# A change to a kernel

A Trainium2 kernel in Tile. Each change is traced through the code before it is run; then its result is given, and at the end why.

## The inputs

From the reference program:

~~~python
D_MODEL = 1024
BATCH = 1
SEQ = 1024
DEPTH = 2
CHUNK = 64
CONV_W = 4
D_FF = 4 * D_MODEL
NORM_EPS = 1e-6
L2_EPS = 1e-6
MIX_W = D_MODEL // 2
MIX_OUT = 2 * MIX_W
GDN_HEADS = 4
GDN_DK = MIX_W // GDN_HEADS
GDN_DV = MIX_W // GDN_HEADS
GLA_HEADS = 4
GLA_DK = MIX_W // (2 * GLA_HEADS)
GLA_DV = MIX_W // GLA_HEADS
GLA_GATE_RANK = 16
GLA_TAU = 16.0
GLA_LOG_GATE_MIN = -1.0
SSD_HEADS = 8
SSD_P = MIX_W // SSD_HEADS
SSD_GROUPS = 2
SSD_STATE = 128
RWKV_HEADS = 8
RWKV_DK = MIX_W // RWKV_HEADS
RWKV_W_RANK = 64
RWKV_A_RANK = 64
RWKV_G_RANK = 128
RWKV_GN_EPS = 64e-5
N_EVEN = (DEPTH + 1) // 2
N_ODD = DEPTH // 2
A_QK = GDN_HEADS * GDN_DK
A_V = GDN_HEADS * GDN_DV
A_QKV = 2 * A_QK + A_V
B_QK = GLA_HEADS * GLA_DK
B_V = GLA_HEADS * GLA_DV
EVEN_SPLITS = (A_QKV, A_V, GDN_HEADS, GDN_HEADS, B_QK, B_QK, B_V, B_V, GLA_GATE_RANK)
EVEN_IN = sum(EVEN_SPLITS)
C_X = SSD_HEADS * SSD_P
C_BC = SSD_GROUPS * SSD_STATE
C_XBC = C_X + 2 * C_BC
D_HK = RWKV_HEADS * RWKV_DK
~~~

The reference program's inputs, by name, type and shape:

~~~text
x: float32 [1, 1024, 1024]
norm_mix_w: float32 [2, 1024]
norm_mlp_w: float32 [2, 1024]
mlp_w1: float32 [2, 1024, 4096]
mlp_w2: float32 [2, 4096, 1024]
final_norm_w: float32 [1024]
even_w_in: float32 [1, 1024, 3608]
gdn_conv_w: float32 [1, 4, 1536]
gdn_a_log: float32 [1, 4]
gdn_dt_bias: float32 [1, 4]
gdn_norm_w: float32 [1, 128]
gla_gate_w2: float32 [1, 16, 256]
gla_gate_b: float32 [1, 256]
gla_norm_w: float32 [1, 128]
even_w_out: float32 [1, 1024, 1024]
odd_w_in: float32 [1, 1024, 3336]
ssd_conv_w: float32 [1, 4, 1024]
ssd_conv_b: float32 [1, 1024]
ssd_dt_bias: float32 [1, 8]
ssd_a_log: float32 [1, 8]
ssd_d: float32 [1, 8]
ssd_norm_w: float32 [1, 512]
rwkv_mu: float32 [1, 1792]
rwkv_w0: float32 [1, 512]
rwkv_w2: float32 [1, 64, 512]
rwkv_a0: float32 [1, 512]
rwkv_a2: float32 [1, 64, 512]
rwkv_g2: float32 [1, 128, 512]
rwkv_k_k: float32 [1, 512]
rwkv_k_a: float32 [1, 512]
rwkv_r_k: float32 [1, 8, 64]
rwkv_gn_w: float32 [1, 512]
rwkv_gn_b: float32 [1, 512]
odd_w_out: float32 [1, 1024, 1024]
~~~

## The kernel

This version passes the check below. Parts that the changes do not touch are left out, as marked.

~~~python
from collections import deque
from contextlib import ExitStack, contextmanager
import concourse.bass as bass
import concourse.tile as tile
from concourse import mybir
from concourse.masks import make_identity
FP32 = mybir.dt.float32
F32R = mybir.dt.float32r
BF16 = mybir.dt.bfloat16
AF = mybir.ActivationFunctionType
ALU = mybir.AluOpType
AX = mybir.AxisListType
MULT, ADD, SUB = ALU.mult, ALU.add, ALU.subtract
PSUM = bass.MemoryType.PSUM
DRAM = bass.MemoryType.DRAM
SEQ, D, FF = 1024, 1024, 4096
NT = SEQ // 128
# ... lines 18 to 24 left out
def heads(t, n):
    return t.rearrange("p (h d) -> p h d", h=n)
class Trunk:
    def __init__(self, ctx, tc, io):
        self.tc, self.nc, self.io = tc, tc.nc, io
        pool = lambda name, bufs, **kw: ctx.enter_context(tc.tile_pool(name=name, bufs=bufs, **kw))
        self.const = pool("const", 1)
        self.hn = pool("hn", 4)
# ... lines 33 to 43 left out
        self.tasks, self.pace, self.acc = [], 1, 0
        self.steps = 0
        self.consts()
    def scope(self, ctx, cls, **bufs):
        self.pools[cls] = (ctx.enter_context(self.tc.tile_pool(name="t" + cls, bufs=1)), bufs)
# ... lines 49 to 54 left out
    def urgent(self):
        return self.tc.high_priority(offset=self.tc.cur_priority)
    def name(self, s):
        self.n += 1
        return f"{s}_{self.n}"
    def scratch(self, kind, n, s, dt=FP32, cls=None):
        cls = cls or self.cls
        pool, bufs = self.pools[cls]
        return pool.tile([128, n], dt, tag=kind + cls, name=self.name(s), bufs=bufs[kind])
    def s2(self, s="s", dt=FP32, cls=None):
        return self.scratch("full", 512, s, dt, cls)
    def h2(self, s="h"):
        return self.scratch("half", 256, s)
    def l2(self, s="l"):
# ... lines 69 to 73 left out
    def pd(self):
        return self.psd.tile([128, 512], FP32, tag="pd", name=self.name("pd"))
    def pt(self):
        return self.pst.tile([128, 512], FP32, tag="pt", name=self.name("pt"))
    def pm(self):
        return self.psm.tile([128, 512], FP32, tag="pm", name=self.name("pm"))
# ... lines 80 to 82 left out
        for _ in range(len(self.pend) if n is None else n):
# ... lines 84 to 109 left out
    def dram(self, name, shape):
        return self.dr.tile(shape, FP32, tag=name, name=name)
    def load(self, out, in_, **kw):
        self.nc.sync.dma_start(out=out, in_=in_, **kw)
    store = load
# ... lines 115 to 119 left out
    def act(self, out, in_, func, **kw):
        self.nc.scalar.activation(out=out, in_=in_, func=func, **kw)
    def cp(self, out, in_):
        self.nc.scalar.copy(out=out, in_=in_)
    def vcp(self, out, in_):
        self.nc.vector.tensor_copy(out=out, in_=in_)
    def tt(self, out, a, b, op=MULT, eng=None):
        (eng or self.nc.vector).tensor_tensor(out=out, in0=a, in1=b, op=op)
    def ts(self, out, a, s1, op0, s2=None, op1=None, eng=None):
        kw = {} if op1 is None else {"op1": op1}
        (eng or self.nc.vector).tensor_scalar(out=out, in0=a, scalar1=s1, scalar2=s2, op0=op0, **kw)
    def stt(self, out, a, s, b, op0=MULT, op1=MULT):
        self.nc.vector.scalar_tensor_tensor(out=out, in0=a, scalar=s, in1=b, op0=op0, op1=op1)
# ... lines 133 to 154 left out
    def split(self, hi, lo, src):
        self.cp(hi, src)
        self.tt(lo, src, hi, SUB)
    def piece(self, cols, k0, nk, width, wcol=None):
        st = self.w.tile([128, 560], FP32, tag="wst", name=self.name("wst"), bufs=3)
        v = st[:, 0:nk * width].rearrange("p (k c) -> p k c", k=nk)
        at = 0
        for ap, c0, n in cols:
            self.load(v[:, :, at:at + n], ap[k0 * 128:(k0 + nk) * 128, c0:c0 + n].rearrange("(k p) c -> p k c", p=128))
            at += n
        hi = self.w.tile([128, 560], F32R, tag="whi", name=self.name("whi"))
        lo = self.w.tile([128, 560], F32R, tag="wlo", name=self.name("wlo"))
        with self.urgent():
            if wcol is not None:
                self.tt(v, v, wcol[:, k0:k0 + nk].rearrange("p (k a) -> p k a", a=1).broadcast_to([128, nk, width]), eng=self.nc.gpsimd)
            self.split(hi[:, 0:nk * width], lo[:, 0:nk * width], st[:, 0:nk * width])
        sh = lambda t: t[:, 0:nk * width].rearrange("p (k c) -> p k c", k=nk)
        return sh(hi), sh(lo)
    def feature_tiles(self, W, tiles, hnT, wcol=None):
        w = [[self.piece([(W, c0, 128)], k0, 4, 128, wcol) for k0 in (0, 4)] for c0, _ in tiles]
        for half in range(2):
            hh, hl = hnT[half]
            for pieces, (_, evac) in zip(w, tiles):
                n = len(self.pend)
                ps = self.pd()
                for k in range(8):
                    hi, lo = (t[:, k % 4, :] for t in pieces[k // 4])
# ... lines 182 to 191 left out
    def token_piece(self, cols, width, hnT, evac, halves=(0, 1), mid=None, w=None):
        w = w or self.token_weights(cols, width)
        for half in halves:
# ... lines 195 to 197 left out
            for tt in range(4):
                n = len(self.pend)
                sl = slice(tt * 128, tt * 128 + 128)
                ps = self.pd()[:, 0:width]
                for k in range(8):
                    hi, lo = (t[:, k % 2, :] for t in w[k // 2])
# ... lines 204 to 209 left out
    def hn_half(self):
        return [self.hn.tile([128, 8, 512], F32R, tag="hn", name=self.name("hn")) for _ in range(2)]
    def hn_tiles(self):
        return [self.hn_half() for _ in range(2)]
    def transpose_split(self, halves, dst, t, scale=(None, None), bank=None):
        hh, hl = dst
        sl = slice((t % 4) * 128, (t % 4) * 128 + 128)
        for q in range(2):
# ... lines 218 to 222 left out
            hi, lo, sc = hh[:, 4 * q:4 * q + 4, sl], hl[:, 4 * q:4 * q + 4, sl], scale[q]
# ... lines 224 to 251 left out
    def normed(self, halves, w, share=True, later=None):
        y = [self.s2("y") for _ in range(2)]
        ws = self.halves(w)
        if share:
            self.tt(y[1], halves[1], ws[1], eng=self.nc.gpsimd)
        r = self.rms(halves)
        def scaled():
            self.stt(y[0], halves[0], r, ws[0])
            if share:
                self.act(y[1], y[1], AF.Identity, scale=r)
            else:
                self.stt(y[1], halves[1], r, ws[1])
            return y
        if later is None:
            return scaled()
        self.later(lambda: later(scaled()))
# ... lines 268 to 276 left out
        ps = self.pt()
# ... lines 278 to 286 left out
        keep[key] = k
# ... lines 288 to 294 left out
    def conv_silu2(self, half, ps, cw, ft, keep, bias=None):
        y = self.s2("cy")
        kw = {} if bias is None else {"bias": bias}
        self.act(y, ps, AF.Identity, scale=cw[:, 3, ft:ft + 1], **kw)
# ... lines 299 to 305 left out
        ps = self.pt()
# ... lines 307 to 312 left out
        self.act(th, ps, AF.Tanh, scale=0.5)
# ... lines 314 to 335 left out
    def decay_rows(self, a, n, d_rows):
        w = 8 * n
        fl = lambda t: t.rearrange("p c h -> p (c h)")
        ps = self.pt()
# ... lines 340 to 347 left out
        rows = self.s2("gr")
# ... lines 349 to 355 left out
    def lanes_inverse(self, dN, dU, L, P, eng=None):
# ... lines 357 to 367 left out
    def even_consts(self):
        io, c = self.io, self.const
# ... lines 370 to 392 left out
    def even(self, hnT, d_o, tail):
        nc, io, tc = self.nc, self.io, self.tc
        gp = nc.gpsimd
        W = io["even_w_in"][0]
        with ExitStack() as ctx:
# ... lines 398 to 411 left out
            R = mk(130, name="glaR")
# ... lines 413 to 453 left out
            def gla_gates():
                us, es = [], []
                for q in range(4):
                    pt = self.pt()
# ... lines 458 to 475 left out
            keep = {}
            def qkv_evac(ft):
                kind, h = ft // 4, ft % 4
                def f(half, ps):
# ... lines 480 to 483 left out
                    def turned():
                        pt = self.transpose4(y)
# ... lines 486 to 531 left out
            def gram(c):
                qk = load_qk(c)
                rows = self.l2("gcr")
# ... lines 535 to 555 left out
            def level(c, out):
                U = Ns.pop(c)
# ... lines 558 to 602 left out
            def chain(c, own, out):
                qk = load_qk(c)
                rows = slice(c * 128, c * 128 + 128)
# ... lines 606 to 611 left out
                U, S, gs = own[0], state["S"], (0, 1)
# ... lines 613 to 633 left out
                x2, xd = hd(self.s2("x2")), hd(self.s2("xd"))
# ... lines 635 to 657 left out
            def output(c, qs, x2, A):
                rows = slice(c * 128, c * 128 + 128)
# ... lines 660 to 677 left out
            def grams():
                parts = [gram(c) for c in range(8)]
# ... lines 680 to 685 left out
            def delta():
# ... lines 687 to 696 left out
                for c in range(8):
# ... lines 698 to 701 left out
                    parts = [chains[c], last] + levels[c + 1:c + 2]
# ... lines 703 to 710 left out
            def gla(c):
                rows = slice(c * 128, c * 128 + 128)
# ... lines 713 to 740 left out
                if c < 7:
                    pt = self.pt()[:, 0:256]
# ... lines 743 to 746 left out
                S = gstate["S"]
# ... lines 748 to 782 left out
            def glas():
                parts = [gla(c) for c in range(8)]
# ... lines 785 to 816 left out
            done = {}
# ... lines 818 to 829 left out
    def odd_consts(self):
        nc, io, c = self.nc, self.io, self.const
        gp = nc.gpsimd
# ... lines 833 to 847 left out
        for hh in range(2):
            rs = slice(64 * hh, 64 * hh + 64)
# ... lines 850 to 853 left out
        for rs in (slice(0, 64), slice(64, 128)):
            gp.tensor_tensor(out=self.r_mask[rs, 0:64], in0=self.le[rs, rs], in1=self.ident[rs, rs], op=SUB)
            gp.tensor_copy(out=self.r_mask[rs, 64:128], in_=self.le[rs, rs])
        self.s_nA = self.bc_row(c, io["ssd_a_log"][0], 8, "s_nA")
        self.act(self.s_nA, self.s_nA, AF.Exp)
        self.s_dtb = self.bc_row(c, io["ssd_dt_bias"][0], 8, "s_dtb")
        self.s_dq = self.bc_row(c, io["ssd_d"][0], 8, "s_dq")
        self.ts(self.s_dq, self.s_dq, 0.25, MULT)
    def odd(self, hnT, d_o, tail):
        nc, io, tc = self.nc, self.io, self.tc
        gp = nc.gpsimd
        W = io["odd_w_in"][0]
        with ExitStack() as ctx:
            P = ctx.enter_context(tc.tile_pool(name="odd", bufs=1))
            self.pace = 7
            self.scope(ctx, "c", half=4, lv=6, q=4)
            d_rec = self.dram("d_rec", [4, 2, 128, 8, 4, 128])
            d_v = self.dram("d_rv", [SEQ, 512])
            d_g = self.dram("d_g", [SEQ, 512])
            d_y = self.dram("d_y", [SEQ, 512])
            d_x = self.dram("d_x", [SEQ, 512])
            d_b = self.dram("d_b", [SEQ, 256])
            d_z = self.dram("d_z", [SEQ, 512])
            d_bc = self.dram("d_bc", [8, 128, 2, 2, 128])
            d_ac = self.dram("d_ac", [64, 128])
            d_N = self.dram("d_Nr", [2, 2, 4, 2, 8, 1024])
            d_U = self.dram("d_Ur", [2, 2, 4, 2, 8, 1024])
# ... lines 881 to 887 left out
            keep = {}
            def mixed(y, half, ps, i):
                self.act(y, ps, AF.Identity, scale=omu[:, i:i + 1])
                self.taps(y, ps, self.carry(half, ps, 1, keep, i), [mu[:, 0, i:i + 1]])
                return y
            Q = ExitStack()
            prep = Q.enter_context(tc.tile_pool(name="prep", bufs=1))
# ... lines 895 to 897 left out
            lo, hi = slice(0, 64), slice(64, 128)
            self.load(w2a2[lo], io["rwkv_w2"][0])
            self.load(w2a2[hi], io["rwkv_a2"][0])
            gp.memset(runs, 1.0)
            gp.memset(runs[:, 0:512:64], 0.0)
            pq = lambda s: prep.tile([128, 512], FP32, tag="pq", name=self.name(s), bufs=11)
            sg = [pq("sg") for _ in range(2)]
            g2 = pq("rg2")
            self.load(g2, io["rwkv_g2"][0])
            def wa_evac(half, ps):
                y = mixed(twxa[:, half * 512:half * 512 + 512], half, ps, 12)
                self.act(y[lo], y[lo], AF.Tanh)
            def xg_evac(half, ps):
# ... lines 911 to 913 left out
                def gates():
                    for t in range(4):
                        pg = self.pt()
# ... lines 917 to 920 left out
                        self.store(d_g[r0:r0 + 128], gt)
# ... lines 922 to 925 left out
            rs = lambda o: slice(64 * o, 64 * o + 64)
            def keys_receptance(p):
                g, q = p // 2, p % 2
                ab = lambda s: prep.tile([128, 8, 128], FP32, tag="ab", name=self.name(s), bufs=3)
                v = {}
                def k_evac(half, ps):
# ... lines 932 to 935 left out
                    self.act(sq, kk, AF.Square)
                    cs = slice(half * 512, half * 512 + 512)
                    pu = self.pm() if p < 2 else self.pt()
                    self.mm(pu, w2a2[lo, p * 128:p * 128 + 128], twxa[lo, cs])
                    u = self.s2("u")
                    self.act(u, pu, AF.Tanh, scale=0.5, bias=self.r_w0[:, 0, p:p + 1])
                    self.ts(u, u, 1.0, ADD, eng=gp)
# ... lines 943 to 949 left out
                    def norms():
                        pn = self.pt()
# ... lines 952 to 957 left out
                        self.cp(c8(rx), cols3(rn, 64))
# ... lines 959 to 963 left out
                def r_evac(half, ps):
                    yk, kk, eP, eN = v.pop(half)
                    yr = mixed(pq("yr"), half, ps, p)
                    pa = self.pm() if p < 2 else self.pt()
                    self.mm(pa, w2a2[hi, p * 128:p * 128 + 128], twxa[hi, half * 512:half * 512 + 512])
                    th = pq("th")
                    self.act(th, pa, AF.Tanh, scale=0.5, bias=self.r_a0[:, 0, p:p + 1])
                    def rows():
# ... lines 972 to 974 left out
                        self.stt(ar[:, :, 1:64], k8[:, :, 1:64], -1.0, p8[:, :, 0:63])
                        self.ts(ar[:, :, 0:1], k8[:, :, 0:1], -1.0, MULT)
                        self.store(d_rec[2 * half:2 * half + 2, g, :, q].rearrange("b p c i -> p b (c i)"), ar.rearrange("p (b c) i -> p b (c i)", b=2))
                        self.stt(kk, th, 1.0, kk, ADD, MULT)
                        self.act(th, th, AF.Identity, scale=self.r_kah[:, p:p + 1], bias=self.r_kaq[:, p:p + 1])
                        self.tt(th, th, yk)
                        self.stt(bk[:, :, 0:64], k8, 0.5, n8)
                        self.tt(bk[:, :, 64:128], c8(th), n8)
                        self.tt(th, th, yr, eng=gp)
                        def ends():
                            self.tt(bk, bk, cols3(eC[:, p, half * 8:half * 8 + 8], 128), eng=gp)
# ... lines 986 to 992 left out
                    def grams(ar, bk, j):
                        G = prep.tile([128, 2, 4, 128], FP32, tag="G", name=self.name("G"), bufs=2)
                        pg = [heads(self.pt(), 4) for _ in range(2)]
# ... lines 996 to 1001 left out
                        self.store(d_rec[b, g, :, 4 + 2 * q:6 + 2 * q].rearrange("p o c i -> p (o c i)"), G.rearrange("p o c i -> p (o c i)"))
                        for k in range(2):
                            s = slice(32 * k, 32 * k + 32)
                            self.store(d_N[g, k, b, q].rearrange("x (j i) -> j x i", j=32), G.rearrange("p o c i -> p (o c) i")[s, :, s])
                    def updates(bk):
                        for j in range(2):
                            pu = heads(self.pt(), 4)
                            for i in range(4):
                                self.tr(pu[:, i], bk[:, 4 * j + i, :])
                            bt = heads(self.s2("bt"), 4)
                            self.cp(bt, pu)
                            self.store(d_rec[2 * half + j, g, :, 2 + q], bt)
                    def shares():
                        pb = self.pt()
                        for j in range(4):
                            self.mm(pb[:, 2 * j:2 * j + 2], th[:, j * 128:j * 128 + 128], self.rk2[:, p, :])
                        self.cp(bonus[:, half * 4:half * 4 + 4, 2 * p:2 * p + 2], pb[:, 0:8].rearrange("p (j h) -> p j h", h=2))
                    self.later(lambda: self.later(rows))
                self.feature_tiles(W, [(2056 + p * 128, k_evac), (1544 + p * 128, r_evac)], hnT)
            def values(p):
                def v_evac(half, ps):
                    y = mixed(self.s2("my"), half, ps, 8 + p)
                    def turned():
                        pv = self.transpose4(y)
                        vt = self.s2("vt")
                        self.cp(vt, pv)
                        self.store(d_v[half * 512:half * 512 + 512, p * 128:p * 128 + 128].rearrange("(c p) d -> p c d", p=128),
# ... lines 1029 to 1037 left out
            def xbc_evac(ft):
                def f(half, ps):
                    y = self.conv_silu2(half, ps, self.s_cw, ft, keep, bias=self.s_cb[:, 0, ft:ft + 1])
                    if ft >= 4:
                        kind, gg = (ft - 4) // 2, ft % 2
                        self.store(d_bc[half * 4:half * 4 + 4, :, gg, kind, :].rearrange("c f t -> f c t"), y.rearrange("p (c t) -> p c t", c=4))
                    def turned():
                        pt = self.transpose4(y)
                        xt = self.s2("xt")
                        self.cp(xt, pt)
                        dst = d_x[:, ft * 128:ft * 128 + 128] if ft < 4 else d_b[:, (ft - 4) * 128:(ft - 4) * 128 + 128]
                        self.store(dst[half * 512:half * 512 + 512].rearrange("(c p) d -> p c d", p=128), xt.rearrange("p (c d) -> p c d", c=4))
# ... lines 1050 to 1052 left out
            a, b = slice(0, 32), slice(32, 64)
            h4 = lambda t: heads(t, 4)
            h2 = lambda t: heads(t, 2)
            hds = [(o, q) for o in range(2) for q in range(2)]
            pairs = lambda g: slice(2 * g, 2 * g + 2)
# ... lines 1058 to 1060 left out
            def pre(g, c, out):
                R = heads(self.big(), 8)
                self.load(R, d_rec[c // 4, g, :, :, c % 4])
                G = R[:, 4:8]
                U = G[0:64, :, 0:64]
                for k, s in enumerate((a, b)):
                    self.load(U[s, :, s], d_U[g, k, c // 4].rearrange("q (o c) n -> c (q o) n", o=2)[c % 4].rearrange("h (j i) -> j h i", j=32))
                uv = h4(self.scratch("lv", 256, "uv"))
                self.load(uv[hi], d_v[c * 64:c * 64 + 64, g * 256:g * 256 + 256].rearrange("t (h d) -> t h d", h=4))
                yield
                T, Z = h4(self.scratch("q", 128, "T")), h4(self.scratch("q", 128, "Z"))
                nc.vector.transpose(out=T[a], in_=U[a, :, a])
                yield
                pz = h4(self.pm()[:, 0:128])
                for h in range(4):
                    self.mm(pz[b, h], G[a, h, b], T[a, h])
                self.cp(Z[b], pz[b])
                yield
                pu = h4(self.pm()[:, 0:128])
                for h in range(4):
                    self.mm(pu[a, h], Z[b, h], U[b, h, b])
                self.cp(U[a, :, b], pu[a])
                yield
                pw, w = h4(self.pm()[:, 0:256]), h4(self.scratch("lv", 256, "w"))
                for o, q in hds:
                    self.mm(pw[lo, 2 * q + o], G[hi, 2 * q + o, lo], uv[hi, 2 * q + o])
                self.cp(w[lo], pw[lo])
                out.extend((R[:, 0:2], R[:, 2:4], G, uv, w))
            def chain(g, c, ar, bt, G, uv, w):
                U = G[0:64, :, 0:64]
                S, Sn = Qs[g][c % 2], Qs[g][(c + 1) % 2]
                r = w
                if c:
                    pa = self.pm()[:, 0:256]
                    for q in range(2):
                        self.mm(h2(pa)[:, q], ar[:, q, :], S[:, q])
                    r = h4(self.h2("r"))
                    self.tt(r[lo], h4(pa)[lo], w[lo], ADD)
                    if c < 15:
                        qe = h2(self.h2("qe"))
                        self.tt(qe, S, eC[:, pairs(g), c:c + 1].broadcast_to([128, 2, 128]))
                yield
                pu = h4(self.pm()[:, 0:256])
                for o, q in hds:
                    self.mm(pu[lo, 2 * q + o], U[:, 2 * q + o], r[lo, 2 * q + o])
                self.cp(uv[lo], pu[lo])
                y = w
                if c:
                    self.cp(y[hi], h4(pa)[hi])
                yield
                if c < 15:
                    pp = h2(self.pm()[:, 0:256])
# ... lines 1113 to 1120 left out
                py = h4(self.pm()[:, 0:256])
                for o, q in hds:
                    self.mm(py[hi, 2 * q + o], G[:, 2 * q + o, hi], uv[:, 2 * q + o])
                if c:
                    self.tt(y[hi], y[hi], py[hi], ADD)
                else:
                    self.vcp(y[hi], py[hi])
                self.store(d_y[c * 64:c * 64 + 64, g * 256:g * 256 + 256], y[hi])
            def rwkv():
                order = [(g, c) for g in range(2) for c in range(16)]
                own = [[] for _ in order]
                pres = [pre(g, c, own[16 * g + c]) for g, c in order]
                def ahead(i):
                    if i < 32:
                        next(pres[i])
# ... lines 1136 to 1138 left out
                for _ in pres[0]:
                    yield
                ahead(1)
                for i, (g, c) in enumerate(order):
                    while i == 14 and 1 not in begun:
                        yield
                    ahead(i + 2)
                    parts = [chain(g, c, *own[i])] + pres[i + 1:i + 2]
                    for _ in range(3):
                        for p in parts:
                            next(p, None)
# ... lines 1150 to 1154 left out
            def post(g, t):
                rs, cs = slice(t * 128, t * 128 + 128), slice(g * 256, g * 256 + 256)
                y, v, z = self.lh("py"), self.lh("pv"), self.lh("pg")
                self.load(y, d_y[rs, cs])
                self.load(v, d_v[rs, cs])
                self.load(z, d_g[rs, cs])
# ... lines 1161 to 1164 left out
                self.tt(h4(y), h4(y), b4(m), SUB)
                sq = self.h2("sq")
                self.act(sq, y, AF.Square)
# ... lines 1168 to 1171 left out
                self.tt(y, y, gnw[:, cs], eng=gp)
                self.tt(h4(v), h4(v), b4(bonus[:, t, 4 * g:4 * g + 4]), eng=gp)
                self.tt(v, v, gnb[:, cs], ADD, eng=gp)
                self.tt(y, y, v, ADD)
                self.tt(y, y, z)
                self.store(d_o[rs, 512 + g * 256:768 + g * 256], y)
# ... lines 1178 to 1180 left out
            def scalars():
# ... lines 1182 to 1184 left out
                self.stt(la, dt, -1.0, bc8(self.s_nA), MULT, MULT)
                self.ts(flat(dt), flat(dt), 0.5, MULT)
                st.update(dt=dt, la=la, eac=eac)
            def sums():
# ... lines 1189 to 1192 left out
                st.update(ngc=gc, eg=eg)
            bank = lambda: self.pm() if (1, 7) in scanned else self.pt()
            def ssd_pre(g, c, out):
                dt, eg = st["dt"], st["eg"]
                n, ts_, hs = slice(c * 128, c * 128 + 128), slice(g * 256, g * 256 + 256), slice(4 * g, 4 * g + 4)
                bc, x, bt = h2(self.lh("bc")), h4(self.lh("sx")), self.scratch("ldq", 128, "sb")
                self.load(bc, d_bc[c, :, g])
                self.load(x, d_x[n, ts_].rearrange("t (h d) -> t h d", h=4))
# ... lines 1201 to 1205 left out
                xdt, y, xdd = (h4(self.h2(n)) for n in ("xdt", "y", "xdd"))
                self.tt(xdt, x, b4(dt[:, c, hs]), eng=gp)
                self.tt(y, x, b4(self.s_dq[:, hs]), eng=gp)
                if c < 7:
                    self.tt(xdd, xdt, b4(eg[:, 1, c, hs]), eng=gp)
# ... lines 1211 to 1221 left out
                out.extend((bc, y, bt, xdd))
            def ssd(g, c, bc, y, bt, xdd):
                eg, eac, S = st["eg"], st["eac"], st.get(g)
                n, ts_, hs = slice(c * 128, c * 128 + 128), slice(g * 256, g * 256 + 256), slice(4 * g, 4 * g + 4)
                fl = lambda t: t.rearrange("p h d -> p (h d)")
                if c < 7:
                    ps = bank()[:, 0:256]
                    self.mm(ps, bt, fl(xdd))
                    Sn = P.tile([128, 256], FP32, tag="sS", name=self.name("sS"), bufs=4)
                    if c:
                        self.tt(h4(Sn), h4(S), b4(eg[:, 2, c, hs]), eng=gp)
# ... lines 1233 to 1236 left out
                if c:
                    pi = bank()[:, 0:256]
                    self.mm(pi, bc[:, 1, :], S)
                    yi = h4(self.h2("yi"))
# ... lines 1241 to 1245 left out
                f, f2, sq = self.small(1, "f"), self.small(1, "f"), self.h2("sq")
                self.act(sq, fl(y), AF.Square, accum_out=f)
# ... lines 1248 to 1250 left out
                self.store(d_o[n, ts_], fl(y))
                done[1, g, c] = self.steps
            def ssd_scan(g):
                own = [[] for _ in range(8)]
                pres = [ssd_pre(g, c, own[c]) for c in range(8)]
                ahead = lambda c: next(pres[c], None) if c < 8 else None
# ... lines 1257 to 1262 left out
                for c in range(8):
                    ahead(c + 2)
                    ahead(c + 1)
                    ssd(g, c, *own[c])
# ... lines 1267 to 1270 left out
            done, scanned, begun = {}, set(), set()
            dtr = mk(8, 8, name="dtr")
            def post_p(g, t):
                with self.core("p"):
                    post(g, t)
                done[0, g, t] = self.steps
# ... lines 1277 to 1296 left out
            begun.add(1)
            Q.close()
            self.scope(ctx, "s", full=3, half=10, q=3, ld=4, ldh=9, ldq=3, sm=10)
            post_pool = ctx.enter_context(tc.tile_pool(name="post", bufs=1))
            gnw = self.bc_row(post_pool, io["rwkv_gn_w"][0], 512, "gnw")
            gnb = self.bc_row(post_pool, io["rwkv_gn_b"][0], 512, "gnb")
            self.scope(ctx, "p", half=1, ldh=5, sm=5)
            self.spawn(posts(), "p", 4, 12)
            self.token_piece([(W, 0, 256), (W, 1536, 8)], 264, hnT, z_evac(0, True))
            with self.core("s"):
                scalars()
            for g in range(2):
                feats(4 + g, 6 + g)
                if g == 0:
                    with self.core("s"):
                        sums()
                feats(2 * g, 2 * g + 1)
                self.flush()
                self.spawn(ssd_scan(g), "s", 2)
            ready = lambda t: all(done.get((k, g, t), 1 << 30) + 4 <= self.steps for k in range(2) for g in range(2))
            self.token_piece([(W, 256, 256)], 256, hnT, z_evac(256, False),
                             mid=lambda: self.spawn(tail.feed(0, 4, ready), "s", 1, 0))
            self.spawn(tail.feed(1, 4, ready), "s", 1, 0)
            while len(self.oT) < 2 or (0, 1, 7) not in done:
                self.step()
            with self.core("s"):
                tail.products(0, self.big)
            self.drain()
    def halves(self, h):
        return [h[:, 0:512], h[:, 512:1024]]
    def seven(self, ps, wt, x, n, start, sl=slice(None)):
        for k in range(n):
            for j, (l, r) in enumerate(((0, 0), (0, 1), (1, 0))):
                self.nc.tensor.matmul(out=ps, lhsT=wt[l][:, k, sl], rhs=x[r][:, k, :], start=start and k + j == 0,
                                      stop=k + j == n + 1, skip_group_check=True)
    def right_factors(self, U, hT):
        hi, lo = hT
# ... lines 1334 to 1342 stand in the diff
        ps = []
        for q in range(2):
            p = self.pt()
            for i in range(4):
# ... lines 1347 to 1429 stand in the diff
        keep(5, s1)
# ... lines 1431 to 1475 stand in the diff
                self.tt(v, v, ps[tt], ADD)
        for b in range(4):
# ... lines 1478 to 1492 stand in the diff
                elif i == 7:
                    src = quads(1, 1), quads(0, 1)
                else:
                    src = quads(1, 0), quad["x"]
                out = quads(0, 1) if i == 7 else quad["x"]
                for j in range(0, 4, 2):
                    self.tt(out[:, j:j + 2], src[0][:, j:j + 2], src[1][:, j:j + 2], SUB, eng=self.nc.gpsimd)
                return out
# ... lines 1501 to 1511 stand in the diff
                new = i in (1, 2, 5)
                if b == 3 and i == 4:
                    done(0, h)
                    for tt in range(4):
                        self.seven(ps[tt], l, r, 4, new, slice(tt * 128, tt * 128 + 128))
                else:
                    for k in range(4):
                        for tt in range(4):
                            sl = slice(tt * 128, tt * 128 + 128)
                            for q, (x, y) in enumerate(((0, 0), (0, 1), (1, 0))):
                                self.nc.tensor.matmul(out=ps[tt], lhsT=l[x][:, k, sl], rhs=r[y][:, k, :], start=new and k + q == 0,
                                                      stop=k + q == 5, skip_group_check=True)
                add(*{1: (0, 0), 2: (0, 0), 5: (1, 1), 6: (0, 1), 3: (0, 1), 7: (1, 1), 4: (1, 0)}[i], ps)
        done(1, h)
def first(K, pool, src, hnT, ap, d_gate):
    K.junk = pool.tile([128, 512], BF16, name="junk")
    x = []
    def load(t):
        hv = [K.l2("x") for _ in range(2)]
        for q in range(2):
            K.load(hv[q], src[t * 128:t * 128 + 128, q * 512:q * 512 + 512])
        x.append(hv)
    ready = deque()
    def norm(t):
        ready.append((K.normed(x[t], w, t % 2), hnT[t // 4], t))
    def turn():
        K.transpose_split(*ready.popleft())
    load(0)
    w = K.bc_row(pool, ap, D, "wmix0")
    load(1)
    norm(0)
    load(2)
    norm(1)
    weights = K.even_weights()
    load(3)
# ... lines 1547 to 1550 left out
    def rest():
# ... lines 1552 to 1555 left out
        for t in range(4, NT):
# ... lines 1557 to 1563 left out
    K.pace = 5
    K.spawn(rest(), "f")
    K.even_first(hnT, d_gate, weights)
    K.junk = None
class Tail:
    def __init__(self, K, d_o, W, d_res, h, scale, gate, done, begin):
        self.K, self.d_o, self.W, self.d_res, self.h, self.scale, self.gate, self.done = K, d_o, W, d_res, h, scale, gate, done
        self.begin = begin
        K.oT = []
    def feed(self, half, lag, ready):
        K = self.K
        oT, todo = K.hn_half(), deque(range(4 * half, 4 * half + 4))
        loaded, gated = deque(), deque()
        while todo or loaded or gated:
            if gated and gated[0][0] <= K.steps:
                _, t, o = gated.popleft()
                K.transpose_split(o, oT, t, self.scale(), bank=K.pm)
            elif loaded and loaded[0][0] <= K.steps:
                _, t, o, z = loaded.popleft()
                for q, zq in enumerate(z):
                    K.tt(o[q], o[q], zq, eng=K.nc.gpsimd)
                gated.append((K.steps + (2 if z else 0), t, o))
            elif todo and len(loaded) + len(gated) < 2 and ready(todo[0]):
                t, o, z = todo.popleft(), [], []
                rows = slice(t * 128, t * 128 + 128)
                for q in range(2):
                    for l, src in ((o, self.d_o), (z, self.gate)):
                        if src is not None:
                            l.append(K.l2("ol") if l is o else K.s2("zl"))
                            K.load(l[-1], src[rows, q * 512:q * 512 + 512])
                loaded.append((K.steps + lag, t, o, z))
            yield
        K.oT.append(oT)
    def products(self, half, tiles):
        K, h = self.K, self.h
        if not half:
            self.begin()
        for t in range(4 * half, 4 * half + 4):
            h.append(tiles())
            K.load(h[t], self.d_res[t * 128:t * 128 + 128])
        for c0 in range(0, 1024, 256):
            def evac(t, ps):
                K.tt(h[t][:, c0:c0 + 256], h[t][:, c0:c0 + 256], ps, ADD)
                if c0 == 768:
                    K.later(lambda: self.done(t))
            K.token_piece([(self.W, c0, 256)], 256, K.oT, evac, halves=(half,))
def build(ctx, tc, io, out):
    K = Trunk(ctx, tc, io)
    x = io["x"][0]
# ... lines 1613 to 1618 stand in the diff
        K.scope(xs, "l", ld=10)
        nx = xs.enter_context(tc.tile_pool(name="nx", bufs=1))
        first(K, nx, x, hnT, io["norm_mix_w"][0], d_gate)
    rows = lambda t: slice(t * 128, t * 128 + 128)
    for layer in range(2):
        with ExitStack() as ls:
# ... lines 1625 to 1645 stand in the diff
                K.even(hnT, d_o, tail)
# ... lines 1647 to 1659 stand in the diff
                for t in range(4 * half, 4 * half + 4):
                    y = K.normed(K.halves(h[t]), wn, t % 2)
                    if layer == 0:
                        K.store(d_h[rows(t)], h[t])
                        if len(hn) <= half:
                            hn.append(K.hn_half())
                        K.transpose_split(y, hn[half], t)
# ... lines 1667 to 1674 stand in the diff
        'odd_w_in', 'ssd_conv_w', 'ssd_conv_b', 'ssd_dt_bias', 'ssd_a_log', 'ssd_d', 'ssd_norm_w', 'rwkv_mu',
        'rwkv_w0', 'rwkv_w2', 'rwkv_a0', 'rwkv_a2', 'rwkv_g2', 'rwkv_k_k', 'rwkv_k_a', 'rwkv_r_k', 'rwkv_gn_w',
        'rwkv_gn_b', 'odd_w_out']
_OUTS = [((1, 1024, 1024), 'float32')]
def kernel(**inputs):
    import numpy as _np
    import concourse.bacc as _bacc
    import concourse.tile as _tile
    from concourse import mybir as _mybir
    from concourse.bass_utils import run_bass_kernel_spmd as _run
    nc = _bacc.Bacc("TRN2", target_bir_lowering=False, num_devices=1)
    arrays, io = {}, {}
    for name in _INS:
        a = _np.ascontiguousarray(inputs[name])
        arrays[f"in_{name}_dram"] = a
        io[name] = nc.dram_tensor(f"in_{name}_dram", a.shape, _mybir.dt.from_np(a.dtype), kind="ExternalInput").ap()
    outs = []
    for i, (shape, dtype) in enumerate(_OUTS):
        dt = _mybir.dt.from_np(_np.dtype(dtype))
        outs.append(nc.dram_tensor(f"out_{i}_dram", shape, dt, kind="ExternalOutput").ap())
    with _tile.TileContext(nc) as tc, ExitStack() as ctx:
        build(ctx, tc, io, outs[0][0])
    r = _run(nc, [arrays], core_ids=[0])
    got = tuple(r.results[0][f"out_{i}_dram"] for i in range(len(_OUTS)))
    return got[0]
~~~

## The check

Each version is built for the chip and then run in the instruction-level simulator with its race detector on. The run must end, and the outputs must be finite and agree with the reference within bounds. A version can fail by a data race, a semaphore race, a deadlock, NaN or inf, wrong values, a read of memory that it has not written, or a refusal by the build. The simulator fills memory that was never written with NaN and refuses most reads of bytes that still belong to an earlier tile. Tile gives a tile its slot at its first write; tiles of one tag take their slots in the order in which the code first writes them, while other ready work may be reordered; a deadlock over slots is found when the kernel is built.

## Change 1, to the kernel above

~~~diff
--- before.py
+++ after.py
@@ -1334,9 +1334,9 @@
         own = [self.hn.tile([128, 8, 512], F32R, tag="hn", name=self.name("hn")) for _ in range(2)]
         own += [U.tile([128, 8, 512], F32R, name=self.name("rf")) for _ in range(3)]
         pair = lambda t: (t[:, 0:4], t[:, 4:8])
-        return {1: (hi[:, 0:4], lo[:, 0:4]), 2: (hi[:, 4:8], lo[:, 4:8]), 3: pair(own[0]), 5: pair(own[1]),
-                6: pair(own[2]), 7: pair(own[3]), 4: pair(own[4])}
-    def second_half(self, R, y, B, j):
+        return {1: (hi[:, 0:4], lo[:, 0:4]), 2: (hi[:, 4:8], lo[:, 4:8]), 5: pair(own[0]), 6: pair(own[1]),
+                3: pair(own[2]), 7: pair(own[3]), 4: pair(own[4])}
+    def second_half(self, y, B, j):
         gp = self.nc.gpsimd
         sl = slice(j * 128, j * 128 + 128)
         v3 = lambda t: t.rearrange("p (k t) -> p k t", k=4)
@@ -1347,83 +1347,92 @@
                 js = slice(i * 128, i * 128 + 128)
                 self.tr(p[:, js], y[q][:, js])
             ps.append(v3(p))
-        first = [v3(R.tile([128, 512], FP32, tag="raw", name=self.name("raw"), bufs=4)) for _ in range(2)]
-        for q, x in enumerate(first):
-            hi, lo = B[1 + q]
-            self.tt(x, hi[:, :, sl], lo[:, :, sl], ADD, eng=gp)
+        b12, t1, t2, t3 = (v3(t) for _ in range(2) for t in self.halves(self.big()))
+        (h1, l1), (h2, l2) = ((t[:, :, sl] for t in B[i]) for i in (1, 2))
         def put(i, x):
             hi, lo = B[i]
             self.cp(hi[:, :, sl], x)
             self.tt(lo[:, :, sl], x, hi[:, :, sl], SUB)
-        b12, t1, t2, t3 = (v3(t) for _ in range(2) for t in self.halves(self.big()))
         self.cp(b12, ps[0])
+        self.tt(t3, ps[1], b12, SUB)
+        self.tt(t1, b12, h1, SUB, eng=gp)
+        self.tt(t1, t1, l1, SUB, eng=gp)
         put(3, ps[1])
-        self.tt(t1, b12, first[0], SUB, eng=gp)
-        self.tt(t3, ps[1], b12, SUB)
-        put(7, t3)
+        yield
         self.tt(t2, ps[1], t1, SUB)
         put(5, t1)
+        yield
         put(6, t2)
-        self.tt(t2, first[1], t2, SUB)
+        self.tt(t2, h2, t2, SUB)
+        self.tt(t2, t2, l2, ADD)
+        yield
+        put(7, t3)
         put(4, t2)
-    def up_group(self, O, W1, g, B, d_s):
+    def factor(self, x):
+        hi, lo = (heads(self.w.tile([128, 560], F32R, tag=n, name=self.name(n))[:, 0:512], 4) for n in ("whi", "wlo"))
+        with self.urgent():
+            self.cp(hi, x)
+            self.tt(lo, x, hi, SUB)
+        return hi, lo
+    def relu2(self, x):
+        self.act(x, x, AF.Relu)
+        self.act(x, x, AF.Square)
+    def up_first(self, O, W1, g, B, d_s, d_x):
+        raw = heads(self.big(), 8)
+        self.load(raw, W1[:, g * 256:g * 256 + 128].rearrange("(k p) c -> p k c", p=128))
+        yield
+        a = self.pm()
+        self.seven(a, self.factor(raw[:, 0:4]), B[1], 4, True)
+        x1, h11 = (O.tile([128, 512], FP32, tag="x", name=self.name("x"), bufs=4) for _ in range(2))
+        self.cp(x1, a)
+        self.store(d_x[g], x1)
+        yield
+        b = self.pd()
+        self.seven(b, self.factor(raw[:, 4:8]), B[2], 4, True)
+        self.tt(h11, x1, b, ADD)
+        self.relu2(h11)
+        self.store(d_s[0, g], h11)
+    def up_rest(self, O, W1, g, B, d_s, d_x):
         gp = self.nc.gpsimd
         raw = []
         for k in range(2):
-            t = self.big().rearrange("p (k c) -> p k c", k=4)
+            t = heads(self.big(), 4)
             self.load(t, W1[k * 512:k * 512 + 512, g * 256:g * 256 + 256].rearrange("(k p) c -> p k c", p=128))
             raw.append(t)
+        o2 = lambda s: O.tile([128, 512], FP32, tag="o", name=self.name(s), bufs=12)
+        x1, h11 = o2("x1"), o2("h11")
+        self.load(x1, d_x[g])
+        self.load(h11, d_s[0, g])
         yield
         (a11, a21), (a12, a22) = ((t[:, :, 0:128], t[:, :, 128:256]) for t in raw)
-        o2 = lambda s: O.tile([128, 512], FP32, tag="o", name=self.name(s), bufs=12)
-        v3 = lambda t: t.rearrange("p (k c) -> p k c", k=4)
-        s = {i: v3(self.s2("ws")) for i in (5, 6, 7, 3)}
+        s = {i: heads(self.s2("ws"), 4) for i in (5, 6, 7, 3)}
         self.tt(s[5], a21, a22, ADD, eng=gp)
         self.tt(s[6], s[5], a11, SUB, eng=gp)
         self.tt(s[3], a12, s[6], SUB, eng=gp)
         self.tt(s[7], a11, a21, SUB, eng=gp)
-        s.update({1: a11, 2: a12, 4: a22})
-        def piece(i):
-            hi, lo = (v3(self.w.tile([128, 560], F32R, tag=n, name=self.name(n))[:, 0:512]) for n in ("whi", "wlo"))
-            with self.urgent():
-                self.cp(hi, s[i])
-                self.tt(lo, s[i], hi, SUB)
-            return hi, lo
-        def relu2(x):
-            self.stt(x, x, 0.0, x, ALU.max, MULT)
-            return x
+        s[4] = a22
         def keep(i, x):
             self.store(d_s[i - 1, g], x)
+        c = self.pt()
+        self.seven(c, self.factor(s[5]), B[5], 4, True)
+        h22 = o2("h22")
+        self.tt(h22, x1, c, ADD)
+        yield
         a = self.pm()
-        self.seven(a, piece(1), B[1], 4, True)
-        x1 = o2("x1")
-        self.cp(x1, a)
+        self.seven(a, self.factor(s[6]), B[6], 4, True)
+        h21 = o2("h21")
+        self.tt(h21, x1, a, ADD)
         yield
-        b = self.pd()
-        self.seven(b, piece(2), B[2], 4, True)
-        self.tt(x1, x1, b, ADD)
-        h11 = relu2(x1)
-        keep(1, h11)
-        yield
-        c = self.pt()
-        self.seven(c, piece(5), B[5], 4, True)
-        x5 = o2("x5")
-        self.cp(x5, c)
-        yield
-        self.seven(a, piece(6), B[6], 4, False)
-        x2 = o2("x2")
-        self.cp(x2, a)
-        yield
-        self.seven(c, piece(3), B[3], 4, False)
-        self.tt(x2, x2, c, ADD)
-        h21 = relu2(x2)
+        self.seven(c, self.factor(s[3]), B[3], 4, False)
+        self.tt(h21, h21, c, ADD)
+        self.relu2(h21)
         s3 = o2("s3")
         self.tt(s3, h11, h21, SUB)
         keep(7, s3)
         yield
-        self.seven(a, piece(7), B[7], 4, False)
-        self.tt(x5, x5, a, ADD)
-        h22 = relu2(x5)
+        self.seven(a, self.factor(s[7]), B[7], 4, False)
+        self.tt(h22, h22, a, ADD)
+        self.relu2(h22)
         keep(4, h22)
         s1, s2 = o2("s1"), o2("s2")
         self.tt(s1, h21, h22, ADD)
@@ -1431,45 +1440,75 @@
         self.tt(s2, s1, h11, SUB)
         keep(6, s2)
         yield
-        self.seven(a, piece(4), B[4], 4, False)
-        h12 = o2("h12")
-        self.act(h12, a, AF.Relu)
-        self.tt(h12, h12, h12)
-        keep(2, h12)
+        self.seven(a, self.factor(s[4]), B[4], 4, False)
+        self.tt(x1, x1, a, ADD)
+        self.relu2(x1)
+        keep(2, x1)
         s4 = o2("s4")
-        self.tt(s4, h12, s2, SUB)
+        self.tt(s4, x1, s2, SUB)
         keep(3, s4)
-    def up(self, O, W1, B, d_s):
-        parts = [self.up_group(O, W1, g, B, d_s) for g in range(16)]
+    def up_start(self, O, W1, B, d_s, d_x, turning):
+        parts = [self.up_first(O, W1, g, B, d_s, d_x) for g in range(16)]
+        next(parts[0])
+        for g in range(16):
+            if g < 15:
+                next(parts[g + 1])
+            next(parts[g])
+            next(turning, None)
+            next(parts[g], None)
+            next(turning, None)
+        for _ in turning:
+            pass
+    def up(self, O, W1, B, d_s, d_x, begin):
+        parts = [self.up_rest(O, W1, g, B, d_s, d_x) for g in range(16)]
         next(parts[0])
         next(parts[0])
         for g in range(16):
             if g < 15:
                 next(parts[g + 1])
-            for _ in range(5):
+            if g in (8, 9):
+                next(begin)
+            for _ in range(3):
                 next(parts[g])
             if g < 15:
                 next(parts[g + 1])
+            else:
+                next(begin, None)
             for _ in parts[g]:
                 pass
-    def down(self, M, W2, d_s, d_h, done):
+    def down_rows(self, W2):
+        return W2.rearrange("(b j z p) c -> b z p j c", b=4, j=4, z=2, p=128)
+    def down_split(self, src, urgent=True):
+        t = self.hn.tile([128, 8, 512], F32R, tag="hn", name=self.name("hn"))
+        with self.urgent() if urgent else ExitStack():
+            for j in range(0, 4, 2):
+                self.cp(t[:, j:j + 2], src[:, j:j + 2])
+                self.tt(t[:, 4 + j:6 + j], src[:, j:j + 2], t[:, j:j + 2], SUB)
+        return t[:, 0:4], t[:, 4:8]
+    def down_start(self, W2, d_s, out):
+        t = self.hn.tile([128, 8, 512], FP32, tag="hn", name=self.name("hn"))
+        for q, src in enumerate((d_s[0, 0:4].rearrange("j p t -> p j t"), self.down_rows(W2)[0, 0][:, :, 0:512])):
+            for j in range(0, 4, 2):
+                self.load(t[:, 4 * q + j:4 * q + j + 2], src[:, j:j + 2])
+        yield
+        out.append(self.down_split(t[:, 0:4], False))
+        yield
+        out.append(self.down_split(t[:, 4:8]))
+    def down(self, M, W2, d_s, d_h, begun, done):
         h = []
         for t in range(NT):
-            h.append(self.big() if t < 4 else M.tile([128, D], FP32, tag="acc", name=self.name("acc"), bufs=4))
-        rows = W2.rearrange("(b j z p) c -> b z p j c", b=4, j=4, z=2, p=128)
+            h.append(self.big() if t < 4 else M[2].tile([128, D], FP32, tag="acc", name=self.name("acc"), bufs=4))
+        rows = self.down_rows(W2)
         order = (1, 2, 5, 6, 3, 7, 4)
-        def raw(tag, bufs, src):
-            t = M.tile([128, 4, 512], FP32, tag=tag, name=self.name(tag), bufs=bufs)
+        def raw(m, src):
+            t = fresh(m)
             for j in range(0, 4, 2):
                 self.load(t[:, j:j + 2], src[:, j:j + 2])
             return t
-        def split(src):
-            t = self.hn.tile([128, 8, 512], F32R, tag="hn", name=self.name("hn"))
-            with self.urgent():
-                for j in range(0, 4, 2):
-                    self.cp(t[:, j:j + 2], src[:, j:j + 2])
-                    self.tt(t[:, 4 + j:6 + j], src[:, j:j + 2], t[:, j:j + 2], SUB)
-            return t[:, 0:4], t[:, 4:8]
+        def fresh(m):
+            tag, bufs = (("sr", 2), ("w2", 5))[m]
+            return M[m].tile([128, 4, 512], FP32, tag=tag, name=self.name(tag), bufs=bufs)
+        split = self.down_split
         def add(half, c, ps):
             for tt in range(4):
                 v = h[4 * half + tt][:, c * 512:c * 512 + 512]
@@ -1478,15 +1517,15 @@
             quad = {}
             def quads(z, c):
                 if (z, c) not in quad:
-                    quad[z, c] = raw("w2", 5, rows[b, z][:, :, c * 512:c * 512 + 512])
+                    quad[z, c] = raw(1, rows[b, z][:, :, c * 512:c * 512 + 512])
                 return quad[z, c]
             def left(i):
-                return raw("sr", 2, d_s[i - 1, 4 * b:4 * b + 4].rearrange("j p t -> p j t"))
+                return raw(0, d_s[i - 1, 4 * b:4 * b + 4].rearrange("j p t -> p j t"))
             def right(i):
                 if i in (1, 2, 3):
                     return quads(*((0, 0), (1, 0), (1, 1))[i - 1])
                 if i == 5:
-                    quad["x"] = M.tile([128, 4, 512], FP32, tag="w2", name=self.name("w2"), bufs=5)
+                    quad["x"] = fresh(1)
                     src = quads(0, 1), quads(0, 0)
                 elif i == 6:
                     src = quads(1, 1), quad["x"]
@@ -1501,11 +1540,14 @@
             a = [self.pm() for _ in range(4)]
             c = None
             for n, i in enumerate(order):
-                l = split(left(i))
-                r = split(right(i))
-                if not b and not n:
-                    for t in range(NT):
-                        self.load(h[t], d_h[t * 128:t * 128 + 128])
+                l, r = begun if not b and not n else (split(left(i)), split(right(i)))
+                if not b and n == 1:
+                    for half, q in ((0, 0), (1, 1), (0, 1), (1, 0)):
+                        for t in range(4 * half, 4 * half + 4):
+                            cs = slice(q * 512, q * 512 + 512)
+                            self.load(h[t][:, cs], d_h[t * 128:t * 128 + 128, cs])
+                        if not half and not q:
+                            quads(0, 0), quads(0, 1)
                 if i in (2, 5):
                     c = [self.pd(), self.pd(), self.pt(), self.pt()]
                 ps = c if i in (2, 5, 3) else a
@@ -1613,6 +1655,7 @@
     d_h = K.dram("d_h", [SEQ, D])
     d_m = K.dram("d_m", [SEQ, D])
     d_s = K.dram("d_s", [7, 16, 128, 512])
+    d_x = K.dram("d_x", [16, 128, 512])
     d_gate = K.dram("d_gate", [SEQ, D])
     hnT = K.hn_tiles()
     with ExitStack() as xs:
@@ -1625,21 +1668,30 @@
             HH = ls.enter_context(tc.tile_pool(name=f"hh{layer}", bufs=1))
             K.big = lambda: HH.tile([128, D], FP32, tag="hh", name=K.name("hh"), bufs=4)
             d_o = K.dram(f"d_o{layer}", [SEQ, D])
-            h, hT, wm, B, second = [], [], [], {}, []
+            h, hT, wm, B, work = [], [], [], {}, deque()
             norm = lambda ap: K.bc_row(K.const, ap, D, K.name("n4w"), tag="n4")
             def turn(t):
                 was, K.cls = K.cls, "f"
                 K.store(d_m[rows(t)], h[t])
-                y = K.normed(K.halves(h[t]), wm[0], t % 2)
                 if t < 4:
+                    y = K.normed(K.halves(h[t]), wm[0], t % 2)
                     if not hT:
                         hT.extend(K.hn_half())
                     K.transpose_split(y, hT, t)
                 else:
-                    if not B:
-                        B.update(K.right_factors(second[0], hT))
-                    K.second_half(second[1], y, B, t - 4)
+                    work.append(t)
                 K.cls = was
+            def turning(U):
+                B.update(K.right_factors(U, hT))
+                y = K.normed(K.halves(h[4]), wm[0], False)
+                yield
+                for t in range(4, NT):
+                    now = y
+                    yield
+                    for i, _ in enumerate(K.second_half(now, B, t - 4)):
+                        if i == 1 and t < 7:
+                            y = K.normed(K.halves(h[t + 1]), wm[0], t % 2 == 0)
+                        yield
             begin = lambda: wm.append(norm(io["norm_mlp_w"][layer]))
             if layer == 0:
                 tail = Tail(K, d_o, io["even_w_out"][0], x, h, lambda: (K.nwa[:, 0], K.nwb[:, 0]), d_gate, turn, begin)
@@ -1647,13 +1699,15 @@
             else:
                 tail = Tail(K, d_o, io["odd_w_out"][0], d_h, h, lambda: (K.nws[:, 0], None), None, turn, begin)
                 K.odd(hnT, d_o, tail)
+            W1, W2 = io["mlp_w1"][layer], io["mlp_w2"][layer]
             with tc.tile_pool(name=f"up{layer}", bufs=1) as U:
                 with tc.tile_pool(name=f"res{layer}", bufs=1) as R:
-                    second.extend((U, R))
                     tail.products(1, lambda: R.tile([128, D], FP32, tag="res", name=K.name("res"), bufs=4))
                     K.flush()
+                    K.up_start(R, W1, {1: (hT[0][:, 0:4], hT[1][:, 0:4]), 2: (hT[0][:, 4:8], hT[1][:, 4:8])}, d_s, d_x, turning(U))
+                begun = []
                 with tc.tile_pool(name=f"out{layer}", bufs=1) as O:
-                    K.up(O, io["mlp_w1"][layer], B, d_s)
+                    K.up(O, W1, B, d_s, d_x, K.down_start(W2, d_s, begun))
             wn = norm(io["norm_mix_w"][1] if layer == 0 else io["final_norm_w"])
             hn = []
             def done(half, h):
@@ -1667,8 +1721,9 @@
                     else:
                         for q in range(2):
                             K.store(out[rows(t), q * 512:q * 512 + 512], y[q])
-            with tc.tile_pool(name=f"down{layer}", bufs=1) as M:
-                K.down(M, io["mlp_w2"][layer], d_s, d_m, done)
+            with ExitStack() as ms:
+                M = [ms.enter_context(tc.tile_pool(name=f"{n}{layer}", bufs=1)) for n in ("sr", "w2", "acc")]
+                K.down(M, W2, d_s, d_m, begun, done)
             hnT = hn
 _INS = ['x', 'norm_mix_w', 'norm_mlp_w', 'mlp_w1', 'mlp_w2', 'final_norm_w', 'even_w_in', 'gdn_conv_w',
         'gdn_a_log', 'gdn_dt_bias', 'gdn_norm_w', 'gla_gate_w2', 'gla_gate_b', 'gla_norm_w', 'even_w_out',
~~~

### Trace

1. Hunks, in order.
 - `right_factors`: 5 and 6 now sit in the two "hn" tiles, 3, 7 and 4 in pool U.
 - `second_half`: becomes a generator, drops the "raw" tiles of R, reads B[1] and B[2] directly.
 - `factor`, `relu2`: new helpers.
 - `up_group`: split into `up_first` (products 1 and 2, tag "x" in R, stores to `d_x` and `d_s[0]`) and `up_rest` (products 5, 6, 3, 7, 4).
 - `up_start`: interleaves `up_first` with `turning`. `up` also drives `begin`.
 - `down_start`: loads an FP32 "hn" tile and makes the first two splits.
 - `down`: three pools, first operands from `begun`, h loads moved to `n == 1`, with a prefetch of two quads.
 - `build`: adds `d_x`, `turning`, and new call orders.

2. Algebra of `second_half`. t1 = b12 - h1 - l1 = B12 - B11. t3 = B22 - B12. t2 = B22 - t1 goes to slot 6. Then t2 = h2 - t2 + l2 = B21 - T2 goes to slot 4. t2 is overwritten only after `put(6, t2)`, and t3 keeps its value until `put(7, t3)`. The factors match the former ones.

3. Algebra of `up_rest`. h22 = M1 + M5. `a` opens with M6, start True, and h21 = M1 + M6. `c` becomes M5 + M3, so h21 = M1+M6+M5+M3. `a` becomes M6+M7, so h22 = M1+M5+M6+M7. Last, x1 = M1+M6+M7+M4. These are the former sums with M1 taken from SBUF rather than left in the bank. `seven` with n = 4 starts at k=0, j=0 and stops at k=3, j=2. Sound.

4. Do `x1` and `h11` have a writer before `up_rest` loads them? `up_first` stores `d_x[g]` and `d_s[0, g]` for all 16 groups. In `up_start`, trip g=0 does the second and third `next` of parts[0], trip 15 those of parts[15], so every store is traced before `up`. The W1 slice of 128 columns with eight k-blocks gives `[128, 8, 128]`, and halves 0:4 and 4:8 meet B[1] and B[2]. Closed by `self.store(d_x[g], x1)`.

5. Slots of "hh" (4) in `up_start`. At g=1 raw1 and raw2 are live, and `second_half` first writes two more: four. At g=2, raw3 needs raw1, whose last read was traced in trip 1. `second_half` for t=4 ends at the second turning step of g=2, and t=5 writes its pair at g=3, with raw3 and raw4 live. Again four. The turning generator needs 18 steps at most and 32 are offered. No cycle.

6. Slots of "hn" (4). hT takes two, own[0] and own[1] two. hT is last read in `up_start`. At g=8 the FP32 tile takes one, at g=9 the left split takes another: four, with B[5] and B[6]. The third tile is written at g=15, after `for _ in range(3)` has traced products 6, 3 and 7 of group 15. B[5] and B[6] were then used for the last time, so a slot comes free. `down_start` has two yields, met by g=8 and g=9, and the third call has a default. `begun` ends with two pairs.

7. Tag "o" has 12 slots. Group g makes 8 tiles, and by the time s4 of g is written, group g+1 has x1, h11 and h22: 11 even if nothing were freed. Tag "x" has 4 slots, two per group, and group g's tiles depend only on earlier work. R keeps 8 KiB for "x" where "raw" had 8 KiB.

8. PSUM: `second_half` holds two pt tiles over its first yield while `up_first` uses pm and pd, so these do not contend within the shown code. The pool sizes are in left-out lines; `down` holding four pm, two pd and two pt fits eight banks.

9. `down`, first operands: `l, r = begun if not b and not n else (...)`. left(1) was d_s[0, 0:4] and right(1) was rows[0,0] columns 0:512. `down_start` loads exactly those, in j pairs, and splits tile halves 0:4 and 4:8. The data agrees.

10. `down`, the h loads. Formerly `if not b and not n:` loaded all eight h tiles before the matmuls of n=0. Now the test is `if not b and n == 1:`. Who writes h before its first read? Run b=0, n=0, i=1: `begun` supplies l and r, no h load is made, ps = a, new is True, and 48 matmuls fill the four pm banks. Then, still inside the loop over n, `add(*{1: (0, 0), ...}[i], ps)` runs as add(0, 0, ps).

11. Is that add deferred? Its body is `v = h[4 * half + tt][:, c * 512:c * 512 + 512]` and `self.tt(v, v, ps[tt], ADD)`, issued at once. With half=0, c=0, tt=0..3, it reads h[0..3][:, 0:512]. Those are fresh `self.big()` tiles made at the head of `down`, and nothing between creation and this add writes them. Their "hh" slots last held the raw W1 tiles of `up_rest`, so the read meets another tile's bytes.

12. Could the later load repair it? At n=1 the loop loads `h[t][:, cs]` from d_h for half 0, q 0 first. That comes after the add in traced order, so Tile orders it as a later write: it overwrites the sum and drops M1 from the first quarter. Even with the read let through, rows 0 to 511, columns 0 to 511 would lack M1 of block 0. The other quarters are first added at n=2 or later, after their loads.

13. The prefetch `quads(0, 0), quads(0, 1)` at n=1 writes two of five w2 slots. quads(1, 0) was not yet requested, because `split(right(2))` ran on the line before; it is in fact requested first, at n=1. At i=5 quad["x"] is the fourth and quads(1,1) at i=6 the fifth. No excess.

14. Weighing. The h read at b=0, n=0 is certain on every schedule, since the add's operand has no writer before it in code. It is met ahead of the lost M1 term. The space, slot and algebra checks closed. The forecast is a refusal of the vector add's read of h[0][:, 0:512], bytes not written by that tile; wrong values would follow only if the read were let through.

Verdict before the run: it reads memory that it has not written, or goes out of bounds (chance of passing: 3 in 100).

### Result

The version read memory that it had not written, or went out of bounds.

~~~text
RuntimeError: Attempt to read data for sbuf tensor hh_1818_9714 (id: 1438) accessed memory that's potentially conflicting with
  - hh_1725_9233 (line 1669, 
~~~

## Trying a fix

Steps 10 and 11 found it. The tensor read, hh_1818_9714, is an h tile of `down`; the bytes still belong to hh_1725_9233, from the `K.big` lambda, line 1669. The message is cut there. The first-quarter load must precede the add of b=0, n=0.

~~~diff
--- before.py
+++ after.py
@@ -1542,5 +1542,5 @@
             for n, i in enumerate(order):
                 l, r = begun if not b and not n else (split(left(i)), split(right(i)))
-                if not b and n == 1:
+                if not b and not n:
                     for half, q in ((0, 0), (1, 1), (0, 1), (1, 0)):
                         for t in range(4 * half, 4 * half + 4):
~~~

All eight h tiles are written before the add of n=0, so M1 lands on loaded residuals. The four hh tiles take slots whose raw tiles were last used in `up_rest`. The prefetch now precedes quads(1, 0), but block 0 still makes five w2 tiles for five slots. The new load order adds no wait on later work. What remains is a numeric or ordering fault in the rest of the change, hidden because the run stopped here. Chance of passing: 90 in 100.

The patched version passed the check.

The pass confirms that loading the `h` tiles ahead of the add of n=0 removes the refusal, and no second fault showed; no chip ran the patched version. It cures the fault. It gives up one part of the change: the `h` loads and the prefetch no longer stand behind the loads of `left(2)` and `right(2)`. The message does not name `down`; that the tensor read is an h tile of `down` is read from the code, and the pass bears it out, since the patch moves only those loads and the prefetch.

## Why change 1 failed

The deciding rule is the checker's, given under "The check": most reads of bytes that still belong to an earlier tile are refused, and this vector add's read is among them. Before the change, `if not b and not n:` put the loads of all `h` tiles ahead of the first matmuls, and so ahead of the first add.

A chip would be harmed too, by the code's own order: the add works on stale bytes, then the n=1 load, a later write of the same columns, replaces the sum. Product 1 of block 0 vanishes from rows 0 to 511, columns 0 to 511 (not run).

The trace in hindsight. The forecast was right, and by the true cause. Steps 10 and 11 decided it. Step 12's lost product is real in the code, not run; the patched version does not have it.

Step 8 is false in "holds two pt tiles over its first yield": `ps[0]` is last read by `self.cp(b12, ps[0])` before it, so only `ps[1]` crosses. Step 13 contradicts itself: "quads(1, 0) was not yet requested" is false, since `right(2)` ran just before the prefetch; its count of five w2 tiles holds.

Step 8 also rested on pool sizes in left-out lines. The stop comes in the simulator, so the build found no slot deadlock in steps 5 to 7. The algebra of steps 2 and 3 was untested by the failing run; the patched version's values, within bounds, bear it out.

To carry over. When the initial load of an accumulator moves to a later trip of a loop, run every trip up to that one by hand and check that nothing in them reads or adds to the accumulator before the load.
